# A change to a kernel

A Trainium2 kernel in Tile for eight cores. Each change is traced through the code before it is run; then its result is given, and at the end why.

## The inputs

From the reference program:

~~~python
D_MODEL = 2048
BATCH = 1
SEQ = 256
DEPTH = 2
GRID_W = 64
CTX_LEN = 256
EPS = 1e-6
NA_HEADS = 16
NA_HEAD_DIM = 128
NA_WIDTH = NA_HEADS * NA_HEAD_DIM
NA_KH = 8
NA_KW = 16
SSD_HEAD_DIM = 64
SSD_WIDTH = D_MODEL
SSD_HEADS = SSD_WIDTH // SSD_HEAD_DIM
SSD_GROUPS = 8
SSD_HPG = SSD_HEADS // SSD_GROUPS
SSD_STATE = 128
SSD_CONV = 5
SSD_CHUNK = 128
SSD_XBC = SSD_WIDTH + 2 * SSD_GROUPS * SSD_STATE
SC_WIDTH = D_MODEL
SC_CONV = 3
MIX_WIDTH = NA_WIDTH + SSD_WIDTH
COL_Q = 0
COL_GATE_A = COL_Q + NA_WIDTH
COL_Z = COL_GATE_A + NA_WIDTH
COL_K = COL_Z + SSD_WIDTH
COL_V = COL_K + NA_WIDTH
COL_XBC = COL_V + NA_WIDTH
COL_DT = COL_XBC + SSD_XBC
EVEN_IN = COL_DT + 2 * SSD_HEADS
ODD_IN = 4 * SC_WIDTH
N_EVEN = (DEPTH + 1) // 2
N_ODD = DEPTH // 2
kernel_name = 'hybrid_natten_ssd_shortconv_dit'
_drawn_inputs = setup_float32
def setup_float32(seed: int = 0) -> dict:
    key = jax.random.key(0)
    ks = jax.random.split(key, 21)
    nrm = jax.random.normal
    dt0 = jnp.exp(jax.random.uniform(ks[11], (N_EVEN, 2, SSD_HEADS), minval=float(np.log(1e-3)), maxval=float(np.log(1e-1))))
    return {
        'x': nrm(ks[0], (BATCH, SEQ, D_MODEL), jnp.float32),
        'c': nrm(ks[1], (BATCH, D_MODEL), jnp.float32),
        'ctx': nrm(ks[2], (BATCH, CTX_LEN, D_MODEL), jnp.float32),
        'c_ctx': nrm(ks[3], (D_MODEL,), jnp.float32),
        'ada_w': nrm(ks[4], (DEPTH, D_MODEL, 3 * D_MODEL), jnp.float32) * (0.5 * D_MODEL ** -0.5),
        'ada_b': nrm(ks[5], (DEPTH, 3 * D_MODEL), jnp.float32) * 0.02,
        'norm_g': 1.0 + 0.05 * nrm(ks[6], (DEPTH, D_MODEL), jnp.float32),
        'na_ssd_w_in': nrm(ks[7], (N_EVEN, D_MODEL, EVEN_IN), jnp.float32) * D_MODEL ** -0.5,
        'ssd_conv_w': nrm(ks[8], (N_EVEN, SSD_CONV, SSD_XBC), jnp.float32) * SSD_CONV ** -0.5,
        'ssd_conv_b': nrm(ks[9], (N_EVEN, SSD_XBC), jnp.float32) * 0.02,
        'ssd_a_log': jnp.log(jax.random.uniform(ks[10], (N_EVEN, 2, SSD_HEADS), minval=1.0, maxval=16.0)),
        'ssd_dt_bias': dt0 + jnp.log(-jnp.expm1(-dt0)),
        'ssd_d': 1.0 + 0.1 * nrm(ks[12], (N_EVEN, SSD_HEADS), jnp.float32),
        'ssd_norm_g': 1.0 + 0.05 * nrm(ks[13], (N_EVEN, SSD_WIDTH), jnp.float32),
        'q_norm_g': 1.0 + 0.05 * nrm(ks[14], (N_EVEN, NA_HEAD_DIM), jnp.float32),
        'k_norm_g': 1.0 + 0.05 * nrm(ks[15], (N_EVEN, NA_HEAD_DIM), jnp.float32),
        'na_rpb': nrm(ks[16], (N_EVEN, NA_HEADS, 2 * NA_KH - 1, 2 * NA_KW - 1), jnp.float32) * 0.1,
        'na_ssd_w_out': nrm(ks[17], (N_EVEN, MIX_WIDTH, D_MODEL), jnp.float32) * MIX_WIDTH ** -0.5,
        'sc_w_in': nrm(ks[18], (N_ODD, D_MODEL, ODD_IN), jnp.float32) * D_MODEL ** -0.5,
        'sc_conv_w': nrm(ks[19], (N_ODD, SC_CONV, SC_WIDTH), jnp.float32) * SC_CONV ** -0.5,
        'sc_w_out': nrm(ks[20], (N_ODD, SC_WIDTH, D_MODEL), jnp.float32) * SC_WIDTH ** -0.5,
    }
def setup_float32(seed=0):
    import zlib
    import numpy as np
    out = dict(_drawn_inputs(seed))
    spreads = {}
    factors = {'ctx': 3.036,
     'ssd_conv_b': 8.0,
     'ssd_d': 7.602,
     'ssd_norm_g': 4.706,
     'q_norm_g': 8.0,
     'k_norm_g': 8.0,
     'na_rpb': 64.0}
    for name, (base, spread) in spreads.items():
        noise = np.random.default_rng([zlib.crc32(name.encode()), seed]).standard_normal(out[name].shape)
        drawn = base * np.exp(spread * noise) if base else spread * noise
        out[name] = jnp.asarray(drawn.astype(out[name].dtype))
    for name, factor in factors.items():
        out[name] = (out[name] * factor).astype(out[name].dtype)
    return out
def setup_inputs():
    return {k: jnp.asarray(v).astype(jnp.bfloat16) for k, v in setup_float32(0).items()}
~~~

## The kernel

This version passes the check below.

~~~python
from concourse.libnrt import CoreAddress, get_dma_mask_from_physical, logical_to_physical_core_id
from concourse import mybir
import concourse.bass as bass
BF = mybir.dt.bfloat16
F = mybir.dt.float32
AF = mybir.ActivationFunctionType
AL = mybir.AluOpType
AX = mybir.AxisListType
GROUPS = [list(range(8))]
EPS = 1e-6
NEG = -1e30
SET_LE = "natural_log_exp_and_others"
def input_shard_spec():
    own = (None, None, ("core_a", "core_b", "hbm"))
    return {"x": own, "ctx": own}
def kernel(tc, ins, outs):
    nc = tc.nc
    V, S, P, T = nc.vector, nc.scalar, nc.gpsimd, nc.tensor
    pid = nc.partition_id()
    out = outs[0]
    w_in = ins["na_ssd_w_in"][0]
    ada_w = ins["ada_w"]
    def own(n, base=0):
        return bass.ds(pid * n + base, n)
    def gate(dma, on):
        tc.add_manual_dep(dma.ins, on.ins.name, mybir.DependencyInfo(mybir.DependencyClass.Sync, mybir.DependencyReason.DATA), reason="dma pacing")
    ET = mybir.EngineType
    class Gather:
        def __init__(self, *dsts):
            self.cm = tc.collective(replica_groups=GROUPS, shared_outs=list(dsts), sems=len(dsts))
            self.cc = self.cm.__enter__()
            self.n, self.left = 0, len(dsts)
        def send(self, dst, src):
            r = self.cc.sems[self.n]
            self.n += 1
            inc = self.cc.remote_dma_broadcast_einops(dst, src, remote_sem=r, repeat="R p f -> S p R f")
            self.cc.wait_inc(r, inc, acquire=[dst])
            if self.n == self.left:
                self.cm.__exit__(None, None, None)
    with (
        tc.sbuf_pool(name="const", bufs=1) as cp,
        tc.sbuf_pool(name="w8", bufs=10) as wp,
        tc.sbuf_pool(name="e8", bufs=3) as ep,
        tc.sbuf_pool(name="wk", bufs=2) as wk,
        tc.psum_pool(name="psm", bufs=4) as pm,
        tc.psum_pool(name="pst", bufs=4) as pt,
        tc.manual_schedule(engines={ET.PE, ET.Activation, ET.SP, ET.DVE}),
    ):
        def w8(name, n=256):
            return wp.tile([128, 16 * 264], BF, name=name, tag="w8")[:, 0:16 * n].rearrange("p (k c) -> p k c", c=n)
        def e8(shape, name):
            return ep.tile(shape, BF, name=name, tag="e8")
        chain = []
        def paced(dma, depth):
            if len(chain) >= depth:
                gate(dma, chain[-depth])
            chain.append(dma)
            return dma
        def bank(name, dt=F):
            return pm.tile([128, 512 if dt == F else 1024], dt, name=name, tag="mm")
        def tbank(name, dt=F):
            return pt.tile([128, 512 if dt == F else 1024], dt, name=name, tag="tr")
        cvec = cp.tile([128, 2, 16], BF, name="cvec")
        xo = cp.tile([128, 4, 256], BF, name="xo")
        nc.scalar.dma_start(out=xo[:, 0:2, :], in_=ins["x"][0].rearrange("(t p) c -> p t c", p=128))
        nc.scalar.dma_start(out=xo[:, 2:4, :], in_=ins["ctx"][0].rearrange("(t p) c -> p t c", p=128))
        nc.scalar.dma_start(out=cvec[:, 0, :], in_=ins["c"][0].rearrange("(p k) -> p k", p=128))
        nc.scalar.dma_start(out=cvec[:, 1, :], in_=ins["c_ctx"][:].rearrange("(p k) -> p k", p=128))
        wa_sh, wa_sc = w8("wa_sh"), w8("wa_sc")
        def ada_load(q):
            return [nc.sync.dma_start(
                out=wt[:, q * 8:(q + 1) * 8, :],
                in_=ada_w[0, :, own(256, base)].rearrange("(p k) c -> p k c", p=128)[:, q * 8:(q + 1) * 8, :])
                for wt, base in ((wa_sh, 0), (wa_sc, 2048))]
        ada_load(0)
        ident = cp.tile([128, 128], BF, name="ident")
        ones = cp.tile([128, 128], BF, name="ones")
        U1 = cp.tile([128, 256], BF, name="U1")
        V1 = cp.tile([128, 256], BF, name="V1")
        flip = cp.tile([128, 128], BF, name="flip")
        Ls = cp.tile([128, 128], BF, name="Ls")
        Us = cp.tile([128, 128], BF, name="Us")
        eps = cp.tile([128, 1], F, name="eps")
        rp = cp.tile([14, 128], BF, name="rp")
        V.memset(eps[:], EPS)
        V.memset(ones[:], 1.0)
        V.memset(rp[:], 0.0)
        V.memset(U1[:], 1.0)
        V.memset(V1[:], 1.0)
        def tri(o, cmp, cm, step, base=0):
            P.affine_select(out=o, in_=ones[:], pattern=[[step, 128]], compare_op=cmp, fill=0.0, base=base, channel_multiplier=cm)
        tri(ident[:], AL.is_equal, 1, -1)
        rowa = cp.tile([8, 256], BF, name="rowa")
        rows = cp.tile([17, 256], BF, name="rows")
        P.dma_start(out=rowa[0:2, :], in_=ins["norm_g"][:, own(256)])
        P.dma_start(out=rowa[2:8, :], in_=ins["ada_b"][:, :].rearrange("l (s d) -> (l s) d", s=3)[:, own(256)])
        sc = cp.tile([128, 2, 16], BF, name="sc")
        ssq = cp.tile([128, 4], F, name="ssq")
        xsqd = e8([128, 4, 256], "xsqd")
        S.preload_act_table_set("silu_and_others")
        sq2 = []
        for o in range(2):
            sq2.append(S.activation(xsqd[:, 2 + o, :], xo[:, 2 + o, :], AF.Square, accum_out=ssq[:, 2 + o:3 + o]))
            sq = V.scalar_tensor_tensor(xsqd[:, o, :], xo[:, o, :], 1.0, xo[:, o, :], op0=AL.mult, op1=AL.mult, accum_out=ssq[:, o:o + 1])
        S.activation(sc[:], cvec[:], AF.Silu)
        S.preload_act_table_set(SET_LE)
        for d in ada_load(1):
            gate(d, sq2[0])
        nc.sync.dma_start(out=rows[6:7, :], in_=ins["ssd_norm_g"][:, own(256)])
        nc.sync.dma_start(out=rows[7:10, :], in_=ins["sc_conv_w"][0, :, own(256)])
        nc.sync.dma_start(out=rows[16:17, 0:128], in_=ins["q_norm_g"][:, :])
        nc.sync.dma_start(out=rows[16:17, 128:256], in_=ins["k_norm_g"][:, :])
        agss = cp.tile([128, 8, 4], F, name="agss")
        agh = cp.tile([128, 2, 2, 8, 256], BF, name="agh")
        gh = Gather(agss[:], *[agh[:, t, c] for t in range(2) for c in range(2)])
        gh.send(agss[:], ssq[:])
        P.dma_start(out=rows[0:5, :], in_=ins["ssd_conv_w"][0, :, own(256)])
        P.dma_start(out=rows[5:6, :], in_=ins["ssd_conv_b"][:, own(256)])
        P.dma_start(out=rows[10:15, :].rearrange("k (g c) -> k g c", g=2), in_=ins["ssd_conv_w"][0, :, 2048:4096].rearrange("k (g c) -> k g c", g=2)[:, :, own(128)])
        P.dma_start(out=rows[15:16, :].rearrange("k (g c) -> k g c", g=2), in_=ins["ssd_conv_b"][:, 2048:4096].rearrange("k (g c) -> k g c", g=2)[:, :, own(128)])
        tri(U1[:, 0:128], AL.is_ge, -1, 1)
        tri(V1[:, 128:256], AL.is_ge, 1, -1)
        tri(Ls[:], AL.is_gt, 1, -1)
        tri(Us[:], AL.is_gt, -1, 1)
        for hf in range(2):
            P.affine_select(out=flip[hf * 64:hf * 64 + 64, :], in_=ones[hf * 64:hf * 64 + 64, :], pattern=[[1, 128]], compare_op=AL.is_equal, fill=0.0, base=-63 - 64 * hf, channel_multiplier=1)
        def load_w(name, src, pat="(k p) c -> p k c", first=None, depth=6, t=None):
            t = w8(name) if t is None else t
            for q in range(2):
                d = nc.sync.dma_start(out=t[:, q * 8:(q + 1) * 8, :], in_=src.rearrange(pat, p=128)[:, q * 8:(q + 1) * 8, :])
                if first is not None and q == 0:
                    gate(d, first)
                paced(d, depth)
            return t
        wxs = load_w("wxs", w_in[:, own(256, 10240)], first=sq2[0])
        hrow = cp.tile([1, 20], BF, name="hrow")
        nc.sync.dma_start(out=hrow[:, 0:8].rearrange("o (d r) -> o d r", d=2), in_=ins["ssd_dt_bias"][0:1, :, own(4)])
        nc.sync.dma_start(out=hrow[:, 8:16].rearrange("o (d r) -> o d r", d=2), in_=ins["ssd_a_log"][0:1, :, own(4)])
        nc.sync.dma_start(out=hrow[:, 16:20], in_=ins["ssd_d"][:, own(4)])
        for h in range(2):
            nc.sync.dma_start(out=rp[h * 7:h * 7 + 7, 48:79], in_=ins["na_rpb"][0, bass.ds(pid * 2 + h, 1), 4:11, :].rearrange("o a b -> (o a) b"))
        vec = cp.tile([128, 2, 25], F, name="vec")
        def to_channels(tile_, o, n):
            vps = tbank("vps", BF)
            for t in range(2):
                T.transpose(vps[:, t * 32:t * 32 + n], tile_[:, t * 128:(t + 1) * 128], ident[0:n, 0:n])
            V.tensor_copy(vec[:, :, o:o + n], vps[:, 0:64].rearrange("p (t n) -> p t n", t=2)[:, :, 0:n])
        G0, G1, BSH0, BSC0, BG0, BSH1, BSC1, BG1 = range(8)
        XT, SNG, SCT, BCT, QK = 8, 14, 15, 18, 24
        def vc(row, t):
            return vec[:, t, row:row + 1]
        to_channels(rowa, 0, 8)
        g01 = cp.tile([128, 2], F, name="g01")
        for t in range(2):
            V.tensor_scalar(g01[:, t:t + 1], vc(BSC0, t), 1.0, vc(G0, t), op0=AL.add, op1=AL.mult)
        def ada(ps, col, wt, ct, first, kts):
            for kt in kts:
                T.matmul(ps[:, col:col + 2], lhsT=wt[:, kt, ct * 128:(ct + 1) * 128], rhs=sc[:, :, kt],
                         start=(first and kt == 0), stop=(kt == 15), skip_group_check=True)
        aps = tbank("aps")
        def warm(n):
            ps = tbank("warm")
            for _ in range(n):
                T.matmul(ps[:], lhsT=ones[:], rhs=ones[:].unsqueeze(1).to_broadcast([128, 4, 128]), start=True, stop=True, skip_group_check=True)
        def ada0(q, *ws):
            for i, (wt, ct) in enumerate(((wa_sh, 0), (wa_sh, 1), (wa_sc, 0), (wa_sc, 1))):
                if i // 2 in ws:
                    ada(aps, 2 * i, wt, ct, i == 0, range(q * 8, q * 8 + 8))
        ada0(0, 0, 1)
        warm(2)
        ada0(1, 0)
        rst0 = cp.tile([128, 4], F, name="rst0")
        xh = e8([128, 4, 256], "xh")
        V.tensor_reduce(rst0[:], agss[:].rearrange("p r t -> p t r"), axis=AX.X, op=AL.add)
        S.activation(rst0[:], rst0[:], AF.Ln, scale=1.0 / 2048, bias=eps[:])
        S.activation(rst0[:], rst0[:], AF.Exp, scale=-0.5)
        xps = tbank("xps", BF)
        for o in range(4):
            V.tensor_scalar(xh[:, o, :], xo[:, o, :], rst0[:, o:o + 1], None, op0=AL.mult)
            for t in range(2):
                T.transpose(xps[:, t * 512 + o * 128:t * 512 + o * 128 + 128], xh[:, o, t * 128:(t + 1) * 128], ident[:])
        ada0(1, 1)
        m0 = cp.tile([128, 4, 2], F, name="m0")
        hm = e8([128, 2, 512], "hm")
        for t in range(2):
            V.tensor_scalar(m0[:, t, :], aps[:, 2 * t:2 * t + 2], vc(BSH0, t), None, op0=AL.add)
            V.tensor_scalar(m0[:, 2 + t, :], aps[:, 4 + 2 * t:6 + 2 * t], vc(G0, t), g01[:, t:t + 1], op0=AL.mult, op1=AL.add)
            for c in range(2):
                m0_done = V.tensor_scalar(hm[:, t, c * 256:c * 256 + 256], xps[:, t * 512 + c * 256:t * 512 + c * 256 + 256],
                                          m0[:, 2 + t, c:c + 1], m0[:, t, c:c + 1], op0=AL.mult, op1=AL.add)
                gh.send(agh[:, t, c], hm[:, t, c * 256:c * 256 + 256])
        xoT = cp.tile([128, 2, 256], F, name="xoT")
        ps = tbank("xop", BF)
        for t in range(2):
            for rt in range(2):
                T.transpose(ps[:, t * 256 + rt * 128:t * 256 + rt * 128 + 128], xo[:, rt, t * 128:(t + 1) * 128], ident[:])
        V.tensor_copy(xoT[:].rearrange("p t r -> p (t r)"), ps[:, 0:512])
        warm(8)
        scr = nc.dram_tensor("rpb_scr", [130, 14], BF)
        rpT = cp.tile([128, 14], BF, name="rpT")
        wdt = cp.tile([128, 16, 36], BF, name="wdt")
        wbc, wz, wg, wkk, wq = [w8(nm) for nm in ("wbc", "wz", "wg", "wkk", "wq")]
        wv = w8("wv", 264)
        load_w("wkk", w_in[:, own(256, 6144)], first=m0_done, t=wkk)
        gate(nc.sync.dma_start(out=wdt[:], in_=w_in[:, bass.ds(pid * 4 + 14336, 36)].rearrange("(k p) c -> p k c", p=128)), m0_done)
        load_w("wv", w_in[:, own(256, 8192)], t=wv[:, :, 8:264])
        for t in range(2):
            paced(nc.sync.dma_start(out=wbc[:, :, t * 128:(t + 1) * 128], in_=w_in[:, own(128, 12288 + 1024 * t)].rearrange("(k p) c -> p k c", p=128)), 6)
        load_w("wz", w_in[:, own(256, 4096)], t=wz)
        load_w("wg", w_in[:, own(256, 2048)], t=wg)
        load_w("wq", w_in[:, own(256, 0)], t=wq)
        wa1 = [load_w(nm, ada_w[l, :, own(256, base)], "(p k) c -> p k c", depth=2)
               for nm, l, base in (("wgate0", 0, 4096), ("wscale1", 1, 2048), ("wshift1", 1, 0), ("wgate1", 1, 4096))]
        wo_b = load_w("wo_b", ins["na_ssd_w_out"][0, 2048:4096, own(256)], depth=2)
        wo_a = load_w("wo_a", ins["na_ssd_w_out"][0, 0:2048, own(256)], depth=2)
        def hrt(t, r, rt):
            return agh[:, t, rt // 2, r, (rt % 2) * 128:(rt % 2) * 128 + 128]
        def proj_c(ps, wt, ct, n):
            for t in range(2):
                for r in range(8):
                    rhs = agh[:, t, 0, r, :] if n == 256 else agh[:, t, :, r, :]
                    T.matmul(ps, lhsT=wt[:, 2 * r + t, ct * 128:(ct + 1) * 128], rhs=rhs, start=(t == 0 and r == 0), stop=(t == 1 and r == 7))
        def proj_r(ps, rt, wt, c0, n):
            for t in range(2):
                for r in range(8):
                    T.matmul(ps, lhsT=hrt(t, r, rt), rhs=wt[:, 2 * r + t, c0:c0 + n], start=(t == 0 and r == 0), stop=(t == 1 and r == 7))
        def conv(ps, nseq, name):
            pad = wk.tile([128, nseq, 260], F, name="pad" + name, tag="pad" + str(nseq), bufs=2 if nseq == 2 else 1)
            V.memset(pad[:, :, 0:2], 0.0)
            V.memset(pad[:, :, 258:260], 0.0)
            S.copy(pad[:, :, 2:258], ps.rearrange("p (s r) -> p s r", s=nseq))
            return pad, nseq, name
        def taps5(cv, taps):
            pad, nseq, name = cv
            acc = wk.tile([128, nseq, 256], F, name="acc" + name, bufs=1)
            V.tensor_scalar(acc[:], pad[:, :, 0:256], taps(0), taps(5), op0=AL.mult, op1=AL.add)
            for k in range(1, 5):
                V.scalar_tensor_tensor(acc[:], pad[:, :, k:k + 256], taps(k), acc[:], op0=AL.mult, op1=AL.add)
            return acc
        xps2 = [bank("xps0"), bank("xps1")]
        for t in range(2):
            for c in range(2):
                for i in range(2):
                    for r in range(8):
                        T.matmul(xps2[i][:, c * 256:c * 256 + 256], lhsT=wxs[:, 2 * r + t, i * 128:(i + 1) * 128], rhs=agh[:, t, c, r, :],
                                 start=(t == 0 and c == 0 and r == 0), stop=(t == 1 and r == 7), skip_group_check=True)
        to_channels(rows, 8, 17)
        rpp = tbank("rpp", BF)
        T.transpose(rpp[:, 0:14], rp[:], ident[0:14, 0:14])
        V.tensor_copy(rpT[:], rpp[:, 0:14])
        hps = tbank("hps")
        T.matmul(hps[:, 0:20], lhsT=ones[0:1, :], rhs=hrow[:], start=True, stop=True)
        hb = cp.tile([128, 20], F, name="hb")
        V.tensor_copy(hb[:], hps[:, 0:20])
        S.activation(hb[:, 8:16], hb[:, 8:16], AF.Exp)
        V.tensor_scalar(hb[:, 8:16], hb[:, 8:16], -1.0, None, op0=AL.mult)
        P.dma_start(out=scr[1:129, :], in_=rpT[:])
        P.dma_start(out=scr[0:1, :], in_=rpT[0:1, :])
        bias = cp.tile([128, 64, 14], BF, name="bias")
        for hf in range(2):
            src = bass.AP(scr.tensor if hasattr(scr, "tensor") else scr, 14 - hf, [[14, 64], [1, 64 * 14]])
            P.dma_start(out=bias[hf * 64:hf * 64 + 64].rearrange("p c a -> p (c a)"), in_=src)
        for hf in range(2):
            v = bias[hf * 64:hf * 64 + 64]
            m = P.affine_select(out=v[:, 0:48, :], in_=v[:, 0:48, :], pattern=[[1, 48], [0, 14]], compare_op=AL.is_ge, fill=NEG, base=8 - 63, channel_multiplier=1)
            gate(m, gh.cc.last_trigger)
            P.affine_select(out=v[:, 16:64, :], in_=v[:, 16:64, :], pattern=[[-1, 48], [0, 14]], compare_op=AL.is_ge, fill=NEG, base=7 - 16 + 63, channel_multiplier=-1)
        U, W_ = U1[:, 0:128], V1[:, 128:256]
        kT = cp.tile([128, 2, 512], BF, name="kT")
        qT = cp.tile([128, 2, 256], BF, name="qT")
        gq = cp.tile([128, 1], F, name="gq")
        V.tensor_scalar(gq[:], vc(QK, 0), 128.0 ** -0.5, None, op0=AL.mult)
        def norm_sq(ps):
            s = wk.tile([128, 512], BF, name="hsq", tag="hsq")
            S.activation(s[:], ps[:], AF.Square)
            return s
        def norm_end(ps, s, o, g):
            ss = tbank("hss")
            T.matmul(ss[:], lhsT=ones[:], rhs=s[:], start=True, stop=True)
            rs = wk.tile([128, 512], F, name="hrs", tag="hrs")
            S.activation(rs[:], ss[:], AF.Ln, scale=1.0 / 128, bias=eps[:])
            S.activation(rs[:], rs[:], AF.Exp, scale=-0.5)
            return lambda: V.scalar_tensor_tensor(o, ps[:], g, rs[:], op0=AL.mult, op1=AL.mult)
        xpad = [conv(xps2[t][:], 2, f"x{t}") for t in range(2)]
        for d in range(2):
            S.copy(wv[:, :, 4 * d:4 * d + 4], wdt[:, :, 32 * d:32 * d + 4])
        kps0 = bank("kps0")
        proj_c(kps0[:], wkk, 0, 512)
        vps = [bank("vpsa"), bank("vpsb")]
        for rt in range(4):
            proj_r(vps[rt // 2][:, rt % 2 * 136:rt % 2 * 136 + 136], rt, wv, 0, 136)
        vpv = [ps[:, 0:272].rearrange("p (a b) -> p a b", b=136) for ps in vps]
        xacc = [taps5(xpad[0], lambda k: vc(XT + k, 0))]
        xacc.append(taps5(xpad[1], lambda k: vc(XT + k, 1)))
        ksq0 = norm_sq(kps0)
        dt = cp.tile([128, 4, 8], F, name="dt")
        dtt = cp.tile([128, 4, 8], F, name="dtt")
        adt = cp.tile([128, 4, 8], BF, name="adt")
        adf = cp.tile([128, 2, 8], F, name="adf")
        for i in range(2):
            V.tensor_tensor(dt[:, 2 * i:2 * i + 2, :], vpv[i][:, :, 0:8], hb[:, 0:8].unsqueeze(1).to_broadcast([128, 2, 8]), op=AL.add)
        V.scalar_tensor_tensor(dtt[:], dt[:], -1.0, dt[:], op0=AL.mult, op1=AL.min)
        S.activation(dtt[:], dtt[:], AF.Exp)
        S.activation(dtt[:], dtt[:], AF.Ln, bias=1.0)
        vrow = cp.tile([128, 4, 256], BF, name="vrow")
        for i in range(2):
            S.copy(vrow[:, 2 * i:2 * i + 2, 0:128], vpv[i][:, :, 8:136])
        V.scalar_tensor_tensor(dt[:], dt[:], 0.0, dtt[:], op0=AL.max, op1=AL.add)
        V.tensor_tensor(adt[:], dt[:], hb[:, 8:16].unsqueeze(1).to_broadcast([128, 4, 8]), op=AL.mult)
        V.tensor_copy(adf[:], adt[:, 0:2, :])
        Lx = e8([128, 8, 384], "Lx")
        def seg_mk(d):
            mks = []
            for r in range(4):
                mk = wk.tile([128, 2, 128], BF, name="mk", tag="mk", bufs=4)
                for kt in range(2):
                    V.tensor_scalar(mk[:, kt, :], (Ls if d == 0 else Us)[:], adf[:, kt, d * 4 + r:d * 4 + r + 1], None, op0=AL.mult)
                mks.append(mk)
            return mks
        def seg(d, mks):
            for r, mk in enumerate(mks):
                e = d * 4 + r
                sp = tbank("sp")
                a, b = (0, 1) if d == 0 else (1, 0)
                R = U1 if d == 0 else V1
                tail = U if d == 0 else W_
                far = slice(128, 256) if d == 0 else slice(0, 128)
                T.matmul(sp[:, 0:256], lhsT=mk[:, a, :], rhs=R[:], start=True, stop=False)
                T.matmul(sp[:, far], lhsT=adt[:, b, e:e + 1].to_broadcast([128, 128]), rhs=tail, start=False, stop=True)
                T.matmul(sp[:, 256:384], lhsT=mk[:, b, :], rhs=tail, start=True, stop=True)
                S.activation(Lx[:, e, :], sp[:, 0:384], AF.Exp)
        def seg_mask(d):
            for r2 in range(2):
                o = Lx[:, d * 4 + r2 * 2:d * 4 + r2 * 2 + 2, :]
                V.tensor_tensor(o, o, cbm[:, d:d + 1, :].to_broadcast([128, 2, 384]), op=AL.mult)
        mk0 = seg_mk(0)
        bps = bank("bps")
        proj_c(bps[:], wbc, 0, 512)
        csp = tbank("csp")
        seqs = [
            (0, [(U, 0, 0)], [(W_, 0, 1), (ones[:], 1, 1)]),
            (1, [(ones[:], 0, 0), (U, 1, 0)], [(W_, 1, 1)]),
            (2, [(Ls[:], 2, 0), (ones[:], 3, 0)], [(Us[:], 2, 1)]),
            (3, [(Ls[:], 3, 0)], [(Us[:], 3, 1), (ones[:], 2, 1)]),
        ]
        for o, fw, bw in seqs:
            for lst in (fw, bw):
                for i, (m, rt, d) in enumerate(lst):
                    T.matmul(csp[:, o * 8 + d * 4:o * 8 + d * 4 + 4], lhsT=m, rhs=adt[:, rt, d * 4:d * 4 + 4], start=(i == 0), stop=(i == len(lst) - 1))
        ecs = cp.tile([128, 4, 8], F, name="ecs")
        S.activation(ecs[:].rearrange("p a b -> p (a b)"), csp[:, 0:32], AF.Exp)
        V.tensor_tensor(ecs[:, 2:4, :], ecs[:, 2:4, :], dt[:, 2:4, :], op=AL.mult)
        seg(0, mk0)
        k0_end = norm_end(kps0, ksq0, kT[:, 0, :], vc(QK, 1))
        mk1 = seg_mk(1)
        k0_end()
        bpad = conv(bps[:], 2, "b")
        ps = bank("cps")
        proj_c(ps[:, 0:256], wbc, 1, 256)
        seg(1, mk1)
        cpad = conv(ps[:, 0:256], 1, "c")
        bacc_ = taps5(bpad, lambda k: vc(BCT + k, 0))
        cacc = taps5(cpad, lambda k: vc(BCT + k, 1))
        S.preload_act_table_set("silu_and_others")
        zps = bank("zps")
        for rt in range(2):
            proj_r(zps[:, rt * 256:rt * 256 + 256], rt, wz, 0, 256)
        xsT = cp.tile([128, 2, 2, 256], BF, name="xsT")
        bT = cp.tile([128, 2, 256], BF, name="bT")
        cT = cp.tile([128, 256], BF, name="cT")
        z = cp.tile([128, 2, 256], BF, name="z")
        sg = cp.tile([128, 2, 256], BF, name="sg")
        for t in range(2):
            S.activation(xsT[:, t], xacc[t][:], AF.Silu)
        S.activation(z[:].rearrange("p t c -> p (t c)"), zps[:], AF.Silu)
        xrow = cp.tile([128, 4, 256], BF, name="xrow")
        for s in (1, 0):
            ps = tbank("xrp", BF)
            for rt in range(2):
                for t in range(2):
                    T.transpose(ps[:, rt * 256 + t * 128:rt * 256 + t * 128 + 128], xsT[:, t, s, rt * 128:rt * 128 + 128], ident[:])
            V.tensor_copy(xrow[:, 2 * s:2 * s + 2, :].rearrange("p a b -> p (a b)"), ps[:, 0:512])
        xw = e8([128, 4, 2, 256], "xw")
        for rt in (2, 3, 0, 1):
            for d in range(2):
                wgt = (dt if rt < 2 else ecs)[:, rt, d * 4:d * 4 + 4].unsqueeze(2).to_broadcast([128, 4, 64])
                (P if rt < 2 else V).tensor_tensor(xw[:, rt, d, :].rearrange("p (r c) -> p r c", r=4), xrow[:, rt, :].rearrange("p (r c) -> p r c", r=4), wgt, op=AL.mult)
        xD = cp.tile([128, 2, 256], BF, name="xD")
        for rt in range(2):
            P.tensor_tensor(xD[:, rt, :].rearrange("p (r c) -> p r c", r=4), xrow[:, rt, :].rearrange("p (r c) -> p r c", r=4),
                            hb[:, 16:20].unsqueeze(2).to_broadcast([128, 4, 64]), op=AL.mult)
        gps = bank("gps")
        for h in range(2):
            proj_c(gps[:, h * 256:h * 256 + 256], wg, h, 256)
        S.activation(bT[:], bacc_[:], AF.Silu)
        S.activation(cT[:], cacc[:, 0, :], AF.Silu)
        S.activation(sg[:].rearrange("p h r -> p (h r)"), gps[:], AF.Silu)
        S.preload_act_table_set(SET_LE)
        brow = cp.tile([128, 2, 128], BF, name="brow")
        ps = tbank("brp", BF)
        for rt in range(2):
            T.transpose(ps[:, rt * 128:128 + rt * 128], bT[:, 1, rt * 128:rt * 128 + 128], ident[:])
        V.tensor_copy(brow[:].rearrange("p a b -> p (a b)"), ps[:, 0:256])
        cb = tbank("cb")
        for j in range(2):
            T.matmul(cb[:, j * 256:j * 256 + 256], lhsT=bT[:, 0, j * 128:j * 128 + 128], rhs=cT[:], start=True, stop=True)
        cbm = cp.tile([128, 2, 384], BF, name="cbm")
        V.tensor_tensor(cbm[:, 0, 0:256], cb[:, 0:256], U1[:], op=AL.mult)
        V.tensor_tensor(cbm[:, 0, 256:384], cb[:, 384:512], U, op=AL.mult)
        V.tensor_tensor(cbm[:, 1, 0:256], cb[:, 256:512], V1[:], op=AL.mult)
        V.tensor_tensor(cbm[:, 1, 256:384], cb[:, 0:128], W_, op=AL.mult)
        qps = bank("qps")
        for h in range(2):
            proj_c(qps[:, h * 256:h * 256 + 256], wq, h, 256)
        for d in range(2):
            seg_mask(d)
        qsq = norm_sq(qps)
        hps2 = tbank("hps2")
        for rt in range(2):
            T.matmul(hps2[:], lhsT=brow[:, rt, :], rhs=xw[:, 2 + rt].rearrange("p d c -> p (d c)"), start=(rt == 0), stop=(rt == 1))
        h0 = cp.tile([128, 512], BF, name="h0")
        S.copy(h0[:], hps2[:])
        pT = cp.tile([128, 2, 4, 256], BF, name="pT")
        ybT = cp.tile([128, 512], BF, name="ybT")
        yaT = cp.tile([128, 2, 256], BF, name="yaT")
        agb = e8([128, 8, 512], "agb")
        aga = e8([128, 2, 8, 256], "aga")
        gab = Gather(agb[:], aga[:, 0], aga[:, 1])
        yb = cp.tile([128, 2, 256], BF, name="yb")
        def scores(h):
            prs, sp_ = [], []
            for qt in range(2):
                sps = bank("sps")
                T.matmul(sps[:], lhsT=qT[:, h, qt * 128:qt * 128 + 128], rhs=kT[:, h, :], start=True, stop=False)
                T.matmul(sps[:, 0:256], lhsT=flip[:], rhs=bias[:, :, h * 7 + 3 - 2 * qt:h * 7 + 7 - 2 * qt].rearrange("p c a -> p a c"), start=False, stop=True)
                mx = wk.tile([128, 1], F, name="mx", tag="mx", bufs=4)
                V.tensor_reduce(mx[:], sps[:], axis=AX.X, op=AL.max, negate=True)
                sp_.append((sps, mx))
            for sps, mx in sp_:
                pr = wk.tile([128, 512], BF, name="pr", tag="pr", bufs=4)
                rsum = wk.tile([128, 1], F, name="rsum", tag="rsum", bufs=4)
                S.activation(pr[:], sps[:], AF.Exp, bias=mx[:], accum_out=rsum[:])
                prs.append((pr, rsum))
            return prs
        def scale_rows(prs):
            for pr, rsum in prs:
                V.reciprocal(rsum[:], rsum[:])
                V.tensor_scalar(pr[:], pr[:], rsum[:], None, op0=AL.mult)
            return [pr for pr, _ in prs]
        def attend(h, prs):
            pps = tbank("pps", BF)
            for qt in range(2):
                for k in range(4):
                    T.transpose(pps[:, k * 256 + qt * 128:k * 256 + qt * 128 + 128], prs[qt][:, k * 128:k * 128 + 128], ident[:])
            if h:
                S.copy(pT[:, h].rearrange("p k q -> p (k q)"), pps[:])
            else:
                V.tensor_copy(pT[:, h].rearrange("p k q -> p (k q)"), pps[:])
        def pv(h):
            ya = tbank("ya")
            for k in range(4):
                T.matmul(ya[:, 0:256], lhsT=vrow[:, k, h * 128:h * 128 + 128], rhs=pT[:, h, k, :], start=(k == 0), stop=(k == 3))
            o = V.tensor_tensor(yaT[:, h, :], ya[:, 0:256], sg[:, h, :], op=AL.mult)
            gab.send(aga[:, h], yaT[:, h, :])
            return o
        def vproj(h, rts):
            ps = bank("vps2")
            for i, rt in enumerate(rts):
                proj_r(ps[:, i * 128:i * 128 + 128], rt, wv, 8 + h * 128, 128)
            S.copy(vrow[:, rts[0]:rts[-1] + 1, h * 128:h * 128 + 128], ps[:, 0:128 * len(rts)].rearrange("p (a b) -> p a b", b=128))
        def y_mm(it):
            off = tbank("yoff")
            T.matmul(off[:], lhsT=cT[:, it * 128:it * 128 + 128], rhs=h0[:], start=True, stop=True)
            yd = tbank("yd")
            T.matmul(yd[:, 0:256], lhsT=ident[:], rhs=xD[:, it, :], start=True, stop=False, skip_group_check=True)
            for r in range(4):
                if it == 0:
                    terms = [(0, 0, 0), (1, 1, 0), (1, 0, 256)]
                else:
                    terms = [(0, 0, 128), (0, 1, 256), (1, 1, 128)]
                for i, (d, j, c0) in enumerate(terms):
                    T.matmul(yd[:, r * 64:r * 64 + 64], lhsT=Lx[:, d * 4 + r, c0:c0 + 128], rhs=xw[:, j, d, r * 64:r * 64 + 64], start=False, stop=False, skip_group_check=True)
            to = wk.tile([128, 512], BF, name="to", tag="to")
            V.tensor_tensor(to[:].rearrange("p (e c) -> p e c", e=8), off[:].rearrange("p (e c) -> p e c", e=8),
                            ecs[:, it, :].unsqueeze(2).to_broadcast([128, 8, 64]), op=AL.mult)
            return yd, to
        def y_fin(it, yd, to):
            for d in range(2):
                T.matmul(yd[:, 0:256], lhsT=ident[:], rhs=to[:, d * 256:d * 256 + 256], start=False, stop=(d == 1), skip_group_check=True)
            y = wk.tile([128, 256], F, name="y", tag="y")
            V.tensor_tensor(y[:], yd[:, 0:256], z[:, it, :], op=AL.mult)
            return y
        def y_norm(it, y):
            ss = wk.tile([128, 1], F, name="yss", tag="yss")
            ysq = wk.tile([128, 256], BF, name="ysq", tag="ysq")
            S.activation(ysq[:], y[:], AF.Square, accum_out=ss[:])
            S.activation(ss[:], ss[:], AF.Ln, scale=1.0 / 256, bias=eps[:])
            S.activation(ss[:], ss[:], AF.Exp, scale=-0.5)
            V.tensor_scalar(yb[:, it, :], y[:], ss[:], None, op0=AL.mult)
        kps1 = bank("kps1")
        for t in range(2):
            for r in range(8):
                T.matmul(kps1[:], lhsT=wkk[:, 2 * r + t, 128:256], rhs=agh[:, t, :, r, :], start=(t == 0 and r == 0), stop=(t == 1 and r == 7))
            if t == 0:
                norm_end(qps, qsq, qT[:].rearrange("p h r -> p (h r)"), gq[:])()
        ksq1 = norm_sq(kps1)
        ys = [y_mm(it) for it in range(2)]
        k1_end = norm_end(kps1, ksq1, kT[:, 1, :], vc(QK, 1))
        e0 = scores(0)
        k1_end()
        vproj(1, [0, 1])
        ys = [y_fin(it, *ys[it]) for it in range(2)]
        for it in range(2):
            y_norm(it, ys[it])
        e1 = scores(1)
        pr0 = scale_rows(e0)
        a1 = bank("a1")
        a1q = [(i, ct, kt) for i in range(4) for ct in range(2) for kt in range(16)]
        n1 = [0]
        def ada1(n):
            for i, ct, kt in a1q[n1[0]:n1[0] + n]:
                T.matmul(a1[:, 4 * i + 2 * ct:4 * i + 2 * ct + 2], lhsT=wa1[i][:, kt, ct * 128:(ct + 1) * 128], rhs=sc[:, :, kt],
                         start=(i + ct + kt == 0), stop=(kt == 15), skip_group_check=True)
            n1[0] += n
        ada1(64)
        ps = tbank("ytp", BF)
        for t in range(2):
            for it in range(2):
                T.transpose(ps[:, t * 256 + it * 128:t * 256 + it * 128 + 128], yb[:, it, t * 128:t * 128 + 128], ident[:])
        for t in range(2):
            yb_done = V.tensor_scalar(ybT[:, t * 256:t * 256 + 256], ps[:, t * 256:t * 256 + 256], vc(SNG, t), None, op0=AL.mult)
        gab.send(agb[:], ybT[:])
        vproj(1, [2, 3])
        pr1 = scale_rows(e1)
        attend(0, pr0)
        attend(1, pr1)
        pv(0)
        ya_done = pv(1)
        def load_sc(i, first):
            return load_w(f"wsc{i}", ins["sc_w_in"][0, :, own(256, 2048 * i)], first=first, depth=2)
        wcg, whv, wgg = load_sc(1, None), load_sc(2, None), load_sc(3, ya_done)
        ypl = [bank("yp0"), bank("yp1")]
        def wout(ct, w, r, k0, st_, sp_):
            T.matmul(ypl[ct][:, 0:256], lhsT=w[:, k0, ct * 128:ct * 128 + 128], rhs=r, start=st_, stop=sp_)
        def wout_b(ct):
            for kt in range(16):
                wout(ct, wo_b, agb[:, kt // 2, (kt % 2) * 256:(kt % 2) * 256 + 256], kt, kt == 0, False)
        def wout_a(ct, h):
            for r in range(8):
                wout(ct, wo_a, aga[:, h, r, :], 2 * r + h, False, h == 1 and r == 7)
        ada1(32)
        wout_b(0)
        wout_a(0, 0)
        m1 = cp.tile([128, 4, 2], F, name="m1")
        for ct in range(2):
            V.tensor_scalar(m1[:, 0, ct:ct + 1], a1[:, 2 * ct:2 * ct + 1], vc(BG0, ct), None, op0=AL.add)
            V.tensor_scalar(g01[:, ct:ct + 1], vc(BSC1, ct), 1.0, None, op0=AL.add)
            V.tensor_scalar(m1[:, 1, ct:ct + 1], a1[:, 4 + 2 * ct:5 + 2 * ct], g01[:, ct:ct + 1], vc(G1, ct), op0=AL.add, op1=AL.mult)
            V.tensor_scalar(m1[:, 2, ct:ct + 1], a1[:, 8 + 2 * ct:9 + 2 * ct], vc(BSH1, ct), None, op0=AL.add)
        x1T = cp.tile([128, 2, 256], F, name="x1T")
        xg = cp.tile([128, 2, 260], BF, name="xg")
        xsq = cp.tile([128, 2, 256], BF, name="xsq")
        agx = e8([128, 2, 8, 260], "agx")
        ags = cp.tile([128, 8, 2], F, name="ags")
        gx = Gather(agx[:, 0], agx[:, 1], ags[:])
        V.memset(xg[:, :, 256:260], 0.0)
        for ct in range(2):
            V.tensor_copy(xg[:, ct, 256:257], m1[:, 2, ct:ct + 1])
        def x1(ct):
            wout_a(ct, 1)
            V.scalar_tensor_tensor(x1T[:, ct, :], ypl[ct][:, 0:256], m1[:, 0, ct:ct + 1], xoT[:, ct, :], op0=AL.mult, op1=AL.add)
            done = V.tensor_scalar(xg[:, ct, 0:256], x1T[:, ct, :], m1[:, 1, ct:ct + 1], None, op0=AL.mult)
            S.activation(xsq[:, ct, :], x1T[:, ct, :], AF.Square)
            gx.send(agx[:, ct], xg[:, ct, :])
            return done
        wbg = load_sc(0, x1(0))
        wout_b(1)
        wout_a(1, 0)
        wso = load_w("wso", ins["sc_w_out"][0, :, own(256)], first=x1(1), depth=2)
        ada1(32)
        def p1(ps, wt, ct, t):
            for r in range(8):
                T.matmul(ps[:, 0:257], lhsT=wt[:, 2 * r + t, ct * 128:ct * 128 + 128], rhs=agx[:, t, r, 0:257], start=(t == 0 and r == 0), stop=(t == 1 and r == 7))
        first = [(bank(nm), w) for nm, w in (("pc0", wcg), ("ph0", whv), ("pg0", wgg), ("pb0", wbg))]
        for ps, w in first[:2]:
            p1(ps, w, 0, 0)
        sps2 = tbank("sps2")
        for rt in range(2):
            for ct in range(2):
                T.matmul(sps2[:, rt:rt + 1], lhsT=xsq[:, ct, rt * 128:rt * 128 + 128], rhs=ones[:, 0:1], start=(ct == 0), stop=(ct == 1))
        sst = cp.tile([128, 2], F, name="sst")
        V.tensor_copy(sst[:], sps2[:, 0:2])
        gx.send(ags[:], sst[:])
        dg = cp.tile([128, 256], BF, name="dg")
        for ct in range(2):
            V.tensor_scalar(m1[:, 3, ct:ct + 1], a1[:, 12 + 2 * ct:13 + 2 * ct], vc(BG1, ct), None, op0=AL.add)
            V.tensor_scalar(dg[:, ct * 128:ct * 128 + 128], ident[:], m1[:, 3, ct:ct + 1], None, op0=AL.mult)
        x1b = cp.tile([128, 2, 2, 256], BF, name="x1b")
        V.tensor_copy(x1b[:, 0], x1T[:])
        V.tensor_tensor(x1b[:, 1], x1T[:], x1b[:, 0], op=AL.subtract)
        for ps, w in first[2:]:
            p1(ps, w, 0, 0)
        rst = cp.tile([128, 2], F, name="rst")
        V.tensor_reduce(rst[:], ags[:].rearrange("p r t -> p t r"), axis=AX.X, op=AL.add)
        S.activation(rst[:], rst[:], AF.Ln, scale=1.0 / 2048, bias=eps[:])
        S.activation(rst[:], rst[:], AF.Exp, scale=-0.5)
        rhl = cp.tile([128, 2, 2], F, name="rhl")
        rhi = cp.tile([128, 2], BF, name="rhi")
        dr = cp.tile([128, 2, 256], BF, name="dr")
        V.tensor_copy(rhi[:], rst[:])
        V.tensor_copy(rhl[:, 0], rhi[:])
        V.tensor_tensor(rhl[:, 1], rst[:], rhl[:, 0], op=AL.subtract)
        for i in range(2):
            for rt in range(2):
                V.tensor_scalar(dr[:, i, rt * 128:rt * 128 + 128], ident[:], rhl[:, i, rt:rt + 1], None, op0=AL.mult)
        for ps, w in first[:2]:
            p1(ps, w, 0, 1)
        gbp = tbank("gbp")
        T.matmul(gbp[:, 0:256], lhsT=ones[:], rhs=dg[:], start=True, stop=True)
        rbp = tbank("rbp")
        for i in range(2):
            T.matmul(rbp[:, 0:256], lhsT=ones[:], rhs=dr[:, i], start=(i == 0), stop=(i == 1))
        rb = cp.tile([128, 256], F, name="rb")
        V.tensor_copy(rb[:], rbp[:, 0:256])
        gb = dg
        V.tensor_copy(gb[:], gbp[:, 0:256])
        for hf in range(2):
            o = wso[:, hf * 8:hf * 8 + 8, :]
            P.tensor_tensor(o, o, gb[:].unsqueeze(1).to_broadcast([128, 8, 256]), op=AL.mult)
        def scaled(ps):
            s = wk.tile([128, 1], F, name="s1", tag="s1", bufs=5)
            V.tensor_copy(s[:], ps[:, 256:257])
            t = wk.tile([128, 256], F, name="t1", tag="t1", bufs=5)
            V.tensor_tensor(t[:], ps[:, 0:256], rb[:], op=AL.mult)
            return t, s
        agu = e8([128, 2, 8, 256], "agu")
        gu = Gather(agu[:, 0], agu[:, 1])
        def proj1(i, ct):
            if ct == 0:
                ps, w = first[i]
                if i > 1:
                    p1(ps, w, 0, 1)
            else:
                ps = bank(f"p1{i}")
                for t in range(2):
                    p1(ps, first[i][1], 1, t)
            return ps
        for ct in range(2):
            pc, ph, pg = proj1(0, ct), proj1(1, ct), proj1(2, ct)
            tcg, scg = scaled(pc)
            S.activation(tcg[:], tcg[:], AF.Identity, bias=scg[:])
            thv, shv = scaled(ph)
            up = wk.tile([128, 258], F, name="up", bufs=2)
            V.memset(up[:, 0:1], 0.0)
            V.memset(up[:, 257:258], 0.0)
            if ct == 0:
                tg, sg1 = scaled(pg)
            V.scalar_tensor_tensor(up[:, 1:257], thv[:], shv[:], tcg[:], op0=AL.add, op1=AL.mult)
            cv = wk.tile([128, 256], F, name="cv", bufs=2)
            V.tensor_scalar(cv[:], up[:, 0:256], vc(SCT, ct), None, op0=AL.mult)
            V.scalar_tensor_tensor(cv[:], up[:, 1:257], vc(SCT + 1, ct), cv[:], op0=AL.mult, op1=AL.add)
            if ct == 1:
                tg, sg1 = scaled(pg)
            S.activation(tg[:], tg[:], AF.Silu, bias=sg1[:])
            V.scalar_tensor_tensor(cv[:], up[:, 2:258], vc(SCT + 2, ct), cv[:], op0=AL.mult, op1=AL.add)
            V.tensor_tensor(cv[:], cv[:], tg[:], op=AL.mult)
            tb, sb = scaled(proj1(3, ct))
            u = wk.tile([128, 256], BF, name="u", bufs=2)
            V.scalar_tensor_tensor(u[:], tb[:], sb[:], cv[:], op0=AL.add, op1=AL.mult)
            gu.send(agu[:, ct], u[:])
        pos = [bank("ops0"), bank("ops1")]
        for rt in range(2):
            n = 0
            for i in range(2):
                for ct in range(2):
                    T.matmul(pos[rt][:, ct * 128:ct * 128 + 128], lhsT=x1b[:, i, ct, rt * 128:rt * 128 + 128], rhs=ident[:], start=(n == 0), stop=False, skip_group_check=True)
                    n += 1
        def last(rt, t):
            for r in range(8):
                T.matmul(pos[rt][:, 0:256], lhsT=agu[:, t, r, rt * 128:rt * 128 + 128], rhs=wso[:, 2 * r + t, :], start=False, stop=(t == 1 and r == 7), skip_group_check=True)
        x2 = wk.tile([128, 2, 256], BF, name="x2", bufs=1)
        with tc.collective(replica_groups=GROUPS, shared_outs=[aga[:, 0], aga[:, 1]], sems=2) as cc:
            for rt in range(2):
                last(rt, 0)
            for rt in range(2):
                last(rt, 1)
                V.tensor_copy(x2[:, rt], pos[rt][:, 0:256])
            for arm in tc.SwitchCoreId([ET.Pool], n=256):
                me = arm.logical % 8
                phys = [logical_to_physical_core_id(arm.logical - me + r, arm.node_id_4) for r in range(8)]
                root = CoreAddress.from_physical(phys[0])
                masks = [get_dma_mask_from_physical(phys[r], phys[0]) for r in range(8)]
                if me == 0:
                    cc.wait_entry_barrier(synchronizes=[aga[:, 0], aga[:, 1]])
                for rt in range(2):
                    if me:
                        cc.remote_dma(aga[:, rt, me], x2[:, rt], remote_sem=cc.sems[rt], pid=root.pnc, routing_id=root.rid, dma_engine_mask=masks[me])
                    else:
                        cc.wait_inc(cc.sems[rt], sum(bin(m).count("1") for m in masks[1:]), acquire=[aga[:, rt]])
        for rt in range(2):
            rows = slice(rt * 128, rt * 128 + 128)
            nc.scalar.dma_start(out=out[0, rows, 0:256], in_=x2[:, rt])
            nc.sync.dma_start(out=out[0, rows, 256:2048], in_=aga[:, rt, 1:8].rearrange("p r c -> p (r c)"))
~~~

## The check

Each version is built for the chip and then run in the instruction-level simulator with its race detector on. The run must end, and the outputs must be finite and agree with the reference within bounds. A version can fail by a data race, a semaphore race, a deadlock, NaN or inf, wrong values, a read of memory that it has not written, or a refusal by the build. The simulator fills memory that was never written with NaN and refuses most reads of bytes that still belong to an earlier tile. Tile gives a tile its slot at its first write; tiles of one tag take their slots in the order in which the code first writes them, while other ready work may be reordered; a deadlock over slots is found when the kernel is built.

## Change 1, to the kernel above

~~~diff
--- before.py
+++ after.py
@@ -213,6 +213,15 @@
                for nm, l, base in (("wgate0", 0, 4096), ("wscale1", 1, 2048), ("wshift1", 1, 0), ("wgate1", 1, 4096))]
         wo_b = load_w("wo_b", ins["na_ssd_w_out"][0, 2048:4096, own(256)], depth=2)
         wo_a = load_w("wo_a", ins["na_ssd_w_out"][0, 0:2048, own(256)], depth=2)
+        x1T = cp.tile([128, 2, 256], F, name="x1T")
+        xsq = cp.tile([128, 2, 256], BF, name="xsq")
+        scf = cp.tile([128, 16], F, name="scf")
+        V.tensor_copy(scf[:], sc[:, 0, :])
+        def ada1_pool(i):
+            acc, last = x1T[:, i, :], xsq[:, i, :]
+            P.tensor_scalar(acc, wa1[i][:, 0, :], scf[:, 0:1], None, op0=AL.mult)
+            for kt in range(1, 16):
+                P.scalar_tensor_tensor(acc if kt < 15 else last, wa1[i][:, kt, :], scf[:, kt:kt + 1], acc, op0=AL.mult, op1=AL.add)
         def hrt(t, r, rt):
             return agh[:, t, rt // 2, r, (rt % 2) * 128:(rt % 2) * 128 + 128]
         def proj_c(ps, wt, ct, n):
@@ -389,6 +398,8 @@
         for rt in range(2):
             P.tensor_tensor(xD[:, rt, :].rearrange("p (r c) -> p r c", r=4), xrow[:, rt, :].rearrange("p (r c) -> p r c", r=4),
                             hb[:, 16:20].unsqueeze(2).to_broadcast([128, 4, 64]), op=AL.mult)
+        for i in range(2):
+            ada1_pool(i)
         gps = bank("gps")
         for h in range(2):
             proj_c(gps[:, h * 256:h * 256 + 256], wg, h, 256)
@@ -515,14 +526,14 @@
         e1 = scores(1)
         pr0 = scale_rows(e0)
         a1 = bank("a1")
-        a1q = [(i, ct, kt) for i in range(4) for ct in range(2) for kt in range(16)]
+        a1q = [(i, ct, kt) for i in range(2, 4) for ct in range(2) for kt in range(16)]
         n1 = [0]
         def ada1(n):
             for i, ct, kt in a1q[n1[0]:n1[0] + n]:
                 T.matmul(a1[:, 4 * i + 2 * ct:4 * i + 2 * ct + 2], lhsT=wa1[i][:, kt, ct * 128:(ct + 1) * 128], rhs=sc[:, :, kt],
-                         start=(i + ct + kt == 0), stop=(kt == 15), skip_group_check=True)
+                         start=(i == 2 and ct + kt == 0), stop=(kt == 15), skip_group_check=True)
             n1[0] += n
-        ada1(64)
+        ada1(32)
         ps = tbank("ytp", BF)
         for t in range(2):
             for it in range(2):
@@ -548,7 +559,9 @@
         def wout_a(ct, h):
             for r in range(8):
                 wout(ct, wo_a, aga[:, h, r, :], 2 * r + h, False, h == 1 and r == 7)
-        ada1(32)
+        for i in range(2):
+            for ct in range(2):
+                T.matmul(a1[:, 4 * i + 2 * ct:4 * i + 2 * ct + 2], lhsT=xsq[:, i, ct * 128:ct * 128 + 128], rhs=ones[:, 0:2], start=False, stop=True, skip_group_check=True)
         wout_b(0)
         wout_a(0, 0)
         m1 = cp.tile([128, 4, 2], F, name="m1")
@@ -557,9 +570,7 @@
             V.tensor_scalar(g01[:, ct:ct + 1], vc(BSC1, ct), 1.0, None, op0=AL.add)
             V.tensor_scalar(m1[:, 1, ct:ct + 1], a1[:, 4 + 2 * ct:5 + 2 * ct], g01[:, ct:ct + 1], vc(G1, ct), op0=AL.add, op1=AL.mult)
             V.tensor_scalar(m1[:, 2, ct:ct + 1], a1[:, 8 + 2 * ct:9 + 2 * ct], vc(BSH1, ct), None, op0=AL.add)
-        x1T = cp.tile([128, 2, 256], F, name="x1T")
         xg = cp.tile([128, 2, 260], BF, name="xg")
-        xsq = cp.tile([128, 2, 256], BF, name="xsq")
         agx = e8([128, 2, 8, 260], "agx")
         ags = cp.tile([128, 8, 2], F, name="ags")
         gx = Gather(agx[:, 0], agx[:, 1], ags[:])
~~~

### Trace

1. The hunks, in order.
 - After `wo_a`: `x1T` (fp32 [128,2,256]) and `xsq` (bf16 [128,2,256]) are declared earlier. `scf` (fp32 [128,16]) is new and is filled on VectorE from `sc[:, 0, :]`. `ada1_pool(i)` is defined over `wa1[i]`, `x1T[:, i, :]` and `xsq[:, i, :]`.
 - After `xD`: `ada1_pool(0)` and `ada1_pool(1)`, 32 GpSimd instructions.
 - At `a1`: `a1q` covers i = 2, 3 only; the `start` condition changes; `ada1(64)` becomes `ada1(32)`.
 - Before `wout_b(0)`: `ada1(32)` is replaced by four matmuls from `xsq` and `ones[:, 0:2]` into `a1`.
 - The late declarations of `x1T` and `xsq` go.

2. Does `scf` hold the right vector? `sc` is written by `S.activation(sc[:], cvec[:], AF.Silu)`, well before the copy, and index 0 of its middle dimension is `c` (`cvec[:, 0, :]`). bf16 to fp32 is exact. Shapes are [128,16] on both sides. The first reader of `scf` is `ada1_pool(0)`, later in the code, and Tile generates the semaphore from VectorE to GpSimd. Closed.

3. The Pool loop by hand, i = 0. First: `x1T[:,0,:] = wa1[0][:,0,:] * scf[:,0:1]`, [128,256]. kt = 1: `acc = wa1[0][:,1,:]*scf[:,1:2] + acc`. kt = 8 is the same with column 8. kt = 15 writes `last = xsq[:,0,:]` in bf16 from `acc`. So sixteen terms are summed, and fp32 holds everything except the final rounding. For i = 1 the rows are `x1T[:,1,:]` and `xsq[:,1,:]`, disjoint from those of i = 0.
 Output and second input of each middle instruction coincide exactly, partition by partition.

4. Is consecutive Pool work safe? The Trainium skill warns that consecutive Pool instructions are no barrier between the Q7 cores when a core reads partitions that another wrote. Here every input and output spans partitions 0 to 127 at the same positions, so core k touches only its own sixteen partitions. Tile also tracks the read-after-write on `acc`. No stale partial sum follows.

5. Operand legality on GpSimd. All operands are in SBUF: `wa1[i]` is a `w8` tile, `scf` is a [P,1] fp32 scalar, and `x1T` and `xsq` are const tiles. No PSUM operand appears, which is the rule the skill states for that engine. Offsets are element-aligned and dim 0 steps one row. Does GpSimd take the `scalar_tensor_tensor` form? The Trainium skill does not say. Its quadrant refusal compares start partitions, and all of these start at 0. The printed lines show no violated rule, but this remains the one open point about the build.

6. Does the arithmetic match the matmuls removed? The old form was a1[ch, 4i+2ct+v] = sum over p and kt of `wa1[i][p,kt,ch]*sc[p,v,kt]`. The new form first sums over kt per partition, then `matmul(lhsT=xsq[:, i, ct*128:...], rhs=ones[:, 0:2])` sums over p. Column v = 0 receives the same sum; column v = 1 now receives the `c` value instead of the `c_ctx` value.
 Is v = 1 read? `m1` reads `a1[:, 2*ct:2*ct+1]`, `a1[:, 4+2*ct:5+2*ct]`, `8+2*ct` and `12+2*ct`, each one column wide and always v = 0. The duplicate is harmless. The bf16 rounding of 128 partials is at most relative 2^-8 each, comparable with other bf16 steps here.

7. The accumulate bits in bank `a1`. The start condition `i == 2 and ct + kt == 0` fires on the first entry (2,0,0), the first matmul issued into the bank. M = 128, so the skill's zero region covers the 2 KiB bank on all four quadrants. Entry (2,0,1) accumulates on columns 8:10. Entry (2,1,0) finds columns 10:12 clear and overwrites.
 The four new matmuls, `start=False`, write columns 0:2, 2:4, 4:6 and 6:8 once each. Their bits are still clear, so they overwrite rather than add to stale data. Matmuls complete in program order on TensorE, and the `ada1(32)` holding the start is earlier. Closed.

8. The counts of `a1q`. It has 2·2·16 = 64 entries. The first `ada1(32)` takes all of i = 2; the remaining call after `wout_a(1, 0)` takes all of i = 3. `m1` rows 0, 1 and 2 need i = 0, 1, 2, all written before; row 3 is computed after the last call. `n1` ends at 64. No column is read unwritten.

9. Reuse of `x1T` and `xsq`. `x1(ct)` writes `x1T[:, ct, :]` on VectorE using `m1`, which depends on `a1`, which depends on `xsq`, the last output of Pool's chain. The old contents are therefore finished with.
 `S.activation(xsq[:, ct, :], ...)` overwrites bytes read by the new matmuls; they come earlier on TensorE and Tile records the write-after-read. For ct = 0, matmuls of i = 0 read that row; for ct = 1, those of i = 1. The same names serve every reader, since the late declarations are removed and no second tile exists. Closed.

10. Can the slots or the Pool queue form a cycle? First writes of tag `w8`: `wa_sh`, `wa_sc`, `wxs`, `wkk`, `wv`, `wbc`, `wz`, `wg`, `wq`, `wgate0` fill ten. `wscale1` is eleventh and needs one of the first ones released; `wa_sh` and `wa_sc` end with `ada0`. So both Pool inputs arrive through DMAs paced only on earlier DMAs and early TensorE work.
 Pool's 32 instructions wait for nothing later. TensorE waits at the four new matmuls for `xsq`; no instruction in Pool's chain needs that point. `wgate0` and `wscale1` are now released after Pool's reads, with no later TensorE reader, so later `w8` tiles gain rather than lose. The gathers on Pool may start later, which is only time.

11. Space. Only `scf` is new. `w8` takes 10·8448 = 84480 bytes; `e8` takes 3·8320 = 24960; const adds to 61120 and `wk` to 41116 before the change: 211676. Padding each tile to 32 bytes adds about 772, giving 212448. With 64 for `scf` the total is 212512, against about 208 KiB. It fits by about 300 bytes on this count.

12. PSUM tags. The tile `a1` of tag `mm` keeps its place in first-write order; the four matmuls use that tile and no new bank. VectorE's reads of `a1` and the later `ada1(32)` touch the same bank, and Tile serializes same-bank accesses by two engines. Closed.

13. Weighing. No race, slot cycle or wrong index was found. The riskiest new access is the reuse of `xsq` as Pool output, matmul operand and later Square output; the dependence through `a1`, `m1` and `x1` closes it. The remaining doubt is GpSimd's acceptance of `scalar_tensor_tensor`, along with the thin space margin. The forecast is that the version passes.

Verdict before the run: it passes the check (chance of passing: 68 in 100).

### Result

The version was refused by the build.

~~~text
ValueError: I-794: Engine Pool is invalid for TensorScalarPtr instruction. Must be DVE. A scalar_tensor_tensor runs only on the Vector engine (DVE), and the compiler refuses the program. Use nc.vector.scalar_tensor_tensor
~~~

## Trying a fix

The message refuses `scalar_tensor_tensor` on engine Pool: its instruction, TensorScalarPtr, must be on DVE. The change adds one such line, `P.scalar_tensor_tensor(...)` in `ada1_pool`; with kt from 1 to 15 and i = 0, 1 it issues 30 of the 32 new Pool instructions. Step 5 left exactly this form open. The other printed uses are on `V`. The opening `P.tensor_scalar` also takes a pointer scalar; whether it would be refused is not shown. This repair keeps the sums on Pool in a form it accepts. The kernel already runs `P.tensor_tensor` with broadcast fp32 operands, for `xw`. Each step therefore becomes a product and an add. The product needs 1024 bytes, more than step 11's spare, but row `1 - i` of `x1T` is free during call i.

~~~diff
--- before.py
+++ after.py
@@ -219,8 +219,9 @@
         V.tensor_copy(scf[:], sc[:, 0, :])
         def ada1_pool(i):
-            acc, last = x1T[:, i, :], xsq[:, i, :]
-            P.tensor_scalar(acc, wa1[i][:, 0, :], scf[:, 0:1], None, op0=AL.mult)
+            acc, prod, last = x1T[:, i, :], x1T[:, 1 - i, :], xsq[:, i, :]
+            P.tensor_tensor(acc, wa1[i][:, 0, :], scf[:, 0:1].to_broadcast([128, 256]), op=AL.mult)
             for kt in range(1, 16):
-                P.scalar_tensor_tensor(acc if kt < 15 else last, wa1[i][:, kt, :], scf[:, kt:kt + 1], acc, op0=AL.mult, op1=AL.add)
+                P.tensor_tensor(prod, wa1[i][:, kt, :], scf[:, kt:kt + 1].to_broadcast([128, 256]), op=AL.mult)
+                P.tensor_tensor(acc if kt < 15 else last, acc, prod, op=AL.add)
         def hrt(t, r, rt):
             return agh[:, t, rt // 2, r, (rt % 2) * 128:(rt % 2) * 128 + 128]
~~~

Only `tensor_tensor` remains in `ada1_pool`, a form Pool already runs here. Each call issues 31 instructions, 62 in all, and allocates nothing. Row 0 of `x1T` is overwritten in call 1 only after `xsq[:, 0, :]` took the first sum; every operand covers the same partitions. The sum stays fp32 until the last add. What remains is the thin space total and a fault elsewhere in the change that the refusal hid; neither seems likely, so a pass is expected. Chance of passing: 85 in 100.

The patched version passed the check.

The run confirms that the build takes the patched `ada1_pool` and that space, values and order hold; the patched version was not run on a chip. The patch cures the fault for the check. It gives up the fused multiply-add, with 62 Pool instructions for 32, and step 3's disjoint rows. The message itself offers `V.scalar_tensor_tensor`, which would take that work off Pool. No run tested the replacement of `P.tensor_scalar` alone.

## Why change 1 failed

The rule that decides the case is the build's own: an instruction form is accepted only on an engine that has it, and this form belongs to the Vector engine. The rule comes from the build's message. Before the change the kernel kept to it: its compute calls on `P` were `affine_select` and `tensor_tensor`, and the fused form was issued on `V` only. Values, counts and slots never come into it.

On a chip. The build refuses this version, so no program exists and nothing reaches a chip.

The trace in hindsight. Step 5 went wrong in its weighing. It asked "Does GpSimd take the `scalar_tensor_tensor` form?", noted that "The printed lines show no violated rule", and left it as "the one open point about the build". Its memory and alignment checks were right, but they do not show that an engine has an instruction. The printed lines did hold evidence: in the starting kernel the compute calls on `P` are `affine_select` and `tensor_tensor`, and every `scalar_tensor_tensor` is on `V`. The Trainium skill's page on VectorE also names that form among the instructions it discusses. None of this proves a refusal, but it should have put a refusal by the build ahead of a pass. Step 13 did name the doubt, yet ranked it below a pass.

Step 4's argument by partitions carries over to the patched version, whose Pool operands also cover the same partitions at the same positions. Step 11's conclusion that the tiles fit is borne out, since the patched version keeps `scf` and adds no tile; the run does not show its exact total. The accumulate argument of step 7 fits the passing result, as the four matmuls are unchanged.

To carry over. When a change moves arithmetic to another engine, check each instruction form against what that engine accepts, apart from memory and alignment; in this case `scalar_tensor_tensor` had to be on the Vector engine, while `tensor_tensor` was accepted on Pool.
